# A change to a kernel

A Trainium2 kernel in raw Bass. Each change is traced through the code before it is run; then its result is given, and at the end why.

## The inputs

From the reference program:

~~~python
D_MODEL = 1024
BATCH = 1
SEQ = 512
DEPTH = 1
NSA_HEADS = 16
NSA_KV_GROUPS = 2
NSA_HEADS_PER_GROUP = NSA_HEADS // NSA_KV_GROUPS
NSA_HEAD_DIM = 64
CMP_BLOCK = 32
CMP_STRIDE = 16
CMP_HIDDEN = 256
SLC_BLOCK = 64
SLC_TOPN = 16
WINDOW = 512
Q_BLOCK = 128
ROPE_THETA = 500000.0
ROPE_DIM = NSA_HEAD_DIM // 4
FORCED_SCORE = 1.0e4
RET_HEADS = 8
RET_KEY_DIM = 64
RET_VAL_DIM = 128
RET_CHUNK = 128
RET_ROPE_THETA = 10000.0
D_FF = 2816
EPS = 1e-6
GN_EPS = 1e-5
NEG_INF = -1e30
NSA_Q_W = NSA_HEADS * NSA_HEAD_DIM
NSA_KV_W = NSA_KV_GROUPS * NSA_HEAD_DIM
NSA_GATE_W = 3 * NSA_HEADS
RET_QK_W = RET_HEADS * RET_KEY_DIM
RET_V_W = RET_HEADS * RET_VAL_DIM
IN_WIDTHS = (NSA_Q_W, NSA_KV_W, NSA_KV_W, NSA_KV_W, NSA_KV_W, NSA_KV_W, NSA_KV_W,
             NSA_GATE_W, RET_QK_W, RET_QK_W, RET_V_W, RET_V_W, 2 * D_MODEL)
D_IN = sum(IN_WIDTHS)
CHUNK = 64
D_MIX = D_MODEL
DIFF_HEADS = 4
DIFF_QK_DIM = 64
DIFF_V_DIM = 2 * DIFF_QK_DIM
DIFF_WIDTH = DIFF_HEADS * DIFF_V_DIM
def setup_inputs(seed=0):
    out = dict(first_inputs(seed))
    for name, value in second_inputs(seed + 1).items():
        if name != "x":
            out[name + "_2"] = value
    return out
def setup_inputs(seed=0):
    import zlib
    import numpy as np
    out = dict(_drawn_inputs(seed))
    spreads = {}
    factors = {'ffn1_norm': 5.458,
     'mix_norm': 4.074,
     'cmp_pos_emb': 3.727,
     'ret_gn_gain': 8.0,
     'ffn2_norm': 7.522,
     'final_norm': 2.933,
     'rel_bias_2': 3.162,
     'ada_b_2': 4.879,
     'norm_g_2': 3.673,
     'diff_q_norm_2': 8.0,
     'diff_k_norm_2': 8.0,
     'diff_lambda_2': 5.944,
     'diff_sub_norm_2': 4.576,
     'mla_q_a_norm_2': 8.0,
     'mla_kv_a_norm_2': 8.0,
     'w_uq_2': 3.551,
     'w_uk_2': 3.914,
     'mla_q_norm_2': 8.0,
     'mla_k_norm_2': 8.0}
    for name, (base, spread) in spreads.items():
        noise = np.random.default_rng([zlib.crc32(name.encode()), seed]).standard_normal(out[name].shape)
        drawn = base * np.exp(spread * noise) if base else spread * noise
        out[name] = __import__('jax').numpy.asarray(drawn.astype(out[name].dtype))
    for name, factor in factors.items():
        out[name] = (out[name] * factor).astype(out[name].dtype)
    return out
~~~

## The kernel

This version passes the check below. Parts that the changes do not touch are left out, as marked.

~~~python
from contextlib import ExitStack
import math
import numpy as np
import concourse.bass as bass
from concourse import mybir
F32 = mybir.dt.float32
F32R = mybir.dt.float32r
BF16 = mybir.dt.bfloat16
I32 = mybir.dt.int32
ALU = mybir.AluOpType
ACT = mybir.ActivationFunctionType
AX = mybir.AxisListType.X
P = 128
S = 512
# ... lines 15 to 51 left out
G_DQ, G_DK, G_SUB, G_QA, G_KVA, G_QN, G_QP, G_KN, G_KP, G_LAM = 48, 49, 50, 51, 53, 54, 55, 56, 57, 58
# ... lines 53 to 81 left out
        seen = np.zeros((P, NCP), np.float32)
# ... lines 83 to 97 left out
def build(nc, A, out):
    ctx = ExitStack()
    with ctx:
        ctx.enter_context(nc.allow_non_contiguous_dma(reason="short vectors of one number a feature"))
        names = {}
        def sem(name):
            if name not in names:
                names[name] = ctx.enter_context(nc.semaphore(name))
            return names[name]
        base = [16512]
        def at(name, shape, dt, offset=None):
# ... lines 109 to 115 left out
        col = at("col", [P, G_END], F32)
# ... lines 117 to 228 left out
        ckr = at("ckr", [P, 2, S], F32, ARENA + 44 * KB)
        c_hi = at("c_hi", [P, 3, S], F32R, ARENA + 48 * KB)
        c_lo = at("c_lo", [P, 3, S], F32R, ARENA + 54 * KB)
        qm = at("qm", [P, 6, S], F32, ARENA + 60 * KB)
        kn = at("kn", [P, 4, S], F32, ARENA + 72 * KB)
# ... lines 234 to 248 left out
        mod_dram = nc.dram_tensor("mod_scratch", [3 * D], F32, kind="Internal").ap()
        bias_dram = nc.dram_tensor("bias_scratch", [4, S, S], F32, kind="Internal").ap()
        bank = [ctx.enter_context(nc.psum_tensor(f"bank{i}", [P, S], F32)) for i in range(4)]
# ... lines 252 to 257 left out
        first_slab, first_acc = {}, {}
# ... lines 259 to 261 left out
        def stage(name, items, accs):
            first_slab[name] = len(slabs)
            first_acc[name] = n_acc[0]
# ... lines 265 to 313 left out
        stage("zg", [cols_slab(wz, (Z_G + c, Z_G + c + 256)) for c in (512, 768, 0, 256)], 8)
# ... lines 315 to 318 left out
        spare = (first_slab["zg"] + 1) % 2
        WH, WL = -32 + 8 * spare, -16 + 8 * spare
        part = lambda name, kb, dt=F32R: at(name, [P, S], dt, ARENA + kb * KB)[:, :]
        q_hi = [part(f"q_hi{h}", kb) for h, kb in enumerate((24, 40, WH, WL))]
        k_hi = [part(f"k_hi{h}", kb) for h, kb in enumerate((26, 42, WH + 2, WL + 2))]
        q_rope = [part(f"q_rope{h}", kb) for h, kb in enumerate((28, 44, WH + 4, WL + 4))]
        kp_hi = [part(f"kp_hi{h}", kb) for h, kb in enumerate((30, 56, WH + 6, WL + 6))]
        KP_AT = (48, 50, 58, 94)
        kp = [part(f"kp{h}", kb, F32) for h, kb in enumerate(KP_AT)]
        kp_lo = [part(f"kp_lo{h}", kb) for h, kb in enumerate(KP_AT)]
        q_lo = at("q_lo", [P, 4, S], F32R, ARENA + 60 * KB)
        k_lo = at("k_lo", [P, 4, S], F32R, ARENA + 72 * KB)
        acc_after = []
        for i, name in enumerate(names_in_order):
            s1 = first_slab[names_in_order[i + 1]] if i + 1 < len(names_in_order) else len(slabs)
            a1 = first_acc[names_in_order[i + 1]] if i + 1 < len(names_in_order) else n_acc[0]
            ns = s1 - first_slab[name]
            acc_after += [first_acc[name] + (a1 - first_acc[name]) // ns * (j + 1) for j in range(ns)]
# ... lines 337 to 345 left out
        acc_full, acc_free = sem("acc_full"), sem("acc_free")
# ... lines 347 to 352 left out
        VECS = [(g, rows_of(v)) for g, v in (
# ... lines 354 to 356 left out
            (G_QN, A["mla_q_norm_2"][0, 0:128]), (G_KN, A["mla_k_norm_2"][0, 0:128]))]
        VECS += [(G_GN, A["ret_gn_gain"][0]), (G_LAM + 4, rows_of(A["mla_q_a_norm_2"][0]))]
        HALF_VECS = [(G_DQ, row_of(A["diff_q_norm_2"][0])), (G_DK, row_of(A["diff_k_norm_2"][0])),
                     (G_QP, row_of(A["mla_q_norm_2"][0, 128:192])), (G_KP, row_of(A["mla_k_norm_2"][0, 128:192])),
# ... lines 361 to 387 left out
        def _(sp):
# ... lines 389 to 394 left out
            count = {}
            early, late = {}, {}
            for i in range(10):
                src = qT[:, i, :] if i < 8 else kv_s[:, i - 8, :]
                tile = i if i < 8 else i + 2
                (late if tile % 2 else early).setdefault(first_slab["qk"] + tile // 2, []).append((src, 8, first_acc["qk"] + tile + 1))
            for i in range(8):
                (late if i % 2 else early).setdefault(first_slab["rqk"] + i // 2, []).append(((rq, rk)[i // 4][:, i % 4, :], 32, first_acc["rqk"] + i + 1))
            late[first_slab["cq"] + 1] = [(ckr[:, 1, :], 32, first_acc["cq"] + 4)]
            late[first_slab["uq"]] = [(qm[:, j, :], 32, first_acc["uq"] + j + 1) for j in (4, 5)]
            def swap_halves(src, half, evacuated):
                r = count.get("swaps", 0)
                count["swaps"] = r + 1
                sp.wait_ge(acc_free, evacuated)
# ... lines 409 to 415 left out
            for s, (parts, kt, w) in enumerate(slabs):
# ... lines 417 to 443 left out
                if s == first_slab["qk"] + 1:
                    sp.wait_ge(acc_full, first_acc["qk"])
# ... lines 446 to 457 left out
                if s == first_slab["zg"] + 1:
# ... lines 459 to 479 left out
                if s == first_slab["zg"] + 2:
# ... lines 481 to 490 left out
                if s == first_slab["ffn2_up0"] + 2:
                    sp.wait_ge(acc_full, first_acc["ffn2_up0"])
# ... lines 493 to 499 left out
            sp.wait_ge(sem("out_stored"), 32 * NT)
        @block.gpsimd
        def _(pool):
            def weigh(u):
                hp, t, br = UNITS[u]
                pool.wait_ge(sem("sum_ready"), attended(u))
                for i, b in enumerate(branches(br)):
                    p_, g0 = Pm[u % 2][:, 0, span(t, i)], 6 * hp + 1 + b
                    ins = pool.tensor_scalar(p_, p_, mstat[:, u % 2, 8 * i + 6:8 * i + 7], gates[:, t, g0:g0 + 1], ALU.mult, ALU.mult)
                ins.then_inc(sem("p_ready"), 1)
# ... lines 510 to 515 stand in the diff
                pool.wait_ge(sem(f"bias_landed{t}"), 16 * (i // 4 + 1))
                pool.wait_ge(sem("p_ready"), attended(U0 + 13 + i))
                pool.tensor_add(bias[:, t, :], bias[:, t, :], hidden[t]).then_inc(sem("bias_ready"), 1)
        count = {}
        def tick(ins, name):
            ins.then_inc(sem(name), 1)
            count[name] = count.get(name, 0) + 1
            return count[name]
        UNITS2 = [(kind, h, t) for kind in (1, 0) for h in range(4) for t in range(NT)]
        eps_sum = lambda v: col[:, G_MOD + v - 16:G_MOD + v - 15]
# ... lines 526 to 536 stand in the diff
            def split_next():
                s = slab_at[0]
                if s >= len(slabs):
                    return
                slab_at[0] += 1
                act.wait_ge(s_raw[s % 2], landed[s])
                if s >= 2:
                    act.wait_ge(acc_full, acc_after[s - 2])
                n = slabs[s][1] * slabs[s][2]
                act.activation(w_hi[s % 2][:, 0:n], w_raw[s % 2][:, 0:n], ACT.Copy).then_inc(s_hi, 1)
            def each_slab(name, tile_work, per_slab, first=0):
                a = first_acc[name]
# ... lines 549 to 556 left out
            def square(n, k):
                act.wait_ge(acc_free, first_acc[(None, "ffn1_down1", "wout", "ffn2_down1")[n]] + k + 1)
# ... lines 559 to 565 left out
                if n == 3:
                    act.activation(xg[:, k, :], x[:, k, :], ACT.Copy, scale=col[:, G_OUT + k:G_OUT + k + 1]).then_inc(sem("xg_ready"), 1)
            def high(n, k):
                act.wait_ge(acc_free, first_acc[("xT", "ffn1_down1", "wout")[n]] + k + 1)
                g = (G_F1, G_MIX, G_F2)[n] + k
                act.activation(h_hi[:, k, :], x[:, k, :], ACT.Copy, scale=col[:, g:g + 1]).then_inc(sem("h_hi_ready"), 1)
# ... lines 572 to 596 left out
            def split_h():
                for k in range(KD):
                    act.wait_ge(sem("hn_ready"), k + 1)
                    act.activation(h_hi[:, k, :], hn[k % 4][:, :], ACT.Copy).then_inc(sem("h_hi_ready"), 1)
                    if k == 3:
                        split_next()
            def norm_square(src):
                q = count.get("ssq", 0)
# ... lines 605 to 616 left out
            act.activation(xstat[:, 2, 0:1], col[:, G_EPS:G_EPS + 1], ACT.Copy)
# ... lines 618 to 622 left out
            for k in range(4, KD):
                act.wait_ge(sem("x_full"), k - 3)
                act.activation(h_hi[:, k, :], bank[k][:, :], ACT.Copy, scale=col[:, G_F1 + k:G_F1 + k + 1]).then_inc(sem("h_hi_ready"), 1)
# ... lines 626 to 634 left out
            def ffn(f, n):
                def gate(i, a):
                    if f == "ffn2" and a < first_acc["ffn2_down0"]:
                        prepare(i)
                    if i % 2 == 0:
                        m = count.get("act_gate", 0)
                        act.wait_ge(acc_free, a + 1)
                        tick(act.activation(silu[m % 2][:, :], silu[m % 2][:, :], ACT.Silu), "act_gate")
                for half in range(2):
                    each_slab(f"{f}_up{half}", gate, 2, 1 - half)
                    if f == "ffn2" and half:
                        for i in range(KD):
                            split_next()
                            tile_done(n)(i, first_acc["ffn2_down1"] + i)
# ... lines 649 to 675 left out
            def vg(i, a):
                act.wait_ge(sem("rst_ready"), 1)
                act.wait_ge(acc_full, a + 1)
# ... lines 679 to 693 left out
            def evac(u, n, maps):
# ... lines 695 to 697 left out
                act.activation(PTm[u % 2][:, 0:maps, 0:n], turned[:, 0:maps, 0:n], ACT.Copy).then_inc(sem("pt_evac"), 1)
# ... lines 699 to 706 left out
            def evac1(u):
# ... lines 708 to 712 left out
                act.activation(pTc[:, t, :, :].rearrange("p j q -> p (j q)"), bank[4][:, :], ACT.Copy).then_inc(sem("pt_evac"), 1)
# ... lines 714 to 722 left out
            def pair_moments(p):
# ... lines 724 to 726 left out
                for h in (2 * p, 2 * p + 1):
                    act.activation(ro[:, h, :], bank[6 + h % 2][:, :], ACT.Copy).then_inc(sem("r_o"), 1)
            def value_rows(i, a):
                s, t = i // 4, i % 4
                act.wait_ge(acc_full, a + 1)
                act.wait_ge(acc_free, a)
                if s:
                    act.wait_ge(sem("rv_ready"), i - 3)
                for e in range(4):
                    ins = act.activation(rv[:, t, s * 512 + e * P:s * 512 + e * P + P], bank[a % 4][:, e * P:e * P + P], ACT.Copy,
                                         scale=col[:, G_RST + t:G_RST + t + 1], accum_out=rsum[:, t, e:e + 1])
                ins.then_inc(acc_free, 1)
# ... lines 739 to 741 left out
            def rg(i, a):
                if i < 3:
                    pair_moments(1 + i)
                if i:
                    act.wait_ge(acc_free, a)
# ... lines 747 to 751 left out
            rg(RH, first_acc["merge"])
            def merge(i, a):
                if i % 2 == 0:
                    j = i // 2
                    act.wait_ge(acc_free, a + 1)
# ... lines 757 to 763 left out
            def bias_out(t):
# ... lines 765 to 767 left out
                act.activation(bout[t % 2][:, :], bank[6 + t % 2][:, :], ACT.Copy, scale=1.0 / SCALE).then_inc(sem("bias_out"), 1)
# ... lines 769 to 782 left out
            def latent_squares(i, a):
                if i == 0:
                    act.wait_ge(acc_free, cq0 + 3)
                    norm_square(cqt[:, 0, :])
                    norm_square(ckr[:, 0, :])
# ... lines 788 to 794 left out
                if i == 4:
                    act.wait_ge(acc_free, dq0 + 4)
# ... lines 797 to 799 left out
            def key_squares(i, a):
                if i == 0:
                    act.wait_ge(acc_free, dq0 + 6)
                    for j in range(2):
                        norm_square(dk[:, j, :])
                    norm_square(ckr[:, 1, :])
                    signs_to(29)
            def query_squares(i, a):
                if i == 0:
                    act.wait_ge(acc_free, uq0 + 4)
                    for h in (0, 2, 1, 3):
                        norm_square(qm[:, h, :])
                    signs_to(32)
            def rest_squares(i, a):
                if i == 0:
                    bias_out(14)
                    bias_out(15)
                    act.wait_ge(acc_free, dkb0 + 2)
                    for j in range(2, 4):
                        norm_square(dk[:, j, :])
                    act.wait_ge(sem("rope_done"), 22)
                    for j in range(4, 6):
                        norm_square(qm[:, j, :])
                if i == 7:
# ... lines 824 to 837 stand in the diff
                    act.wait_ge(sem("rst_ready"), 2)
                if i == 7:
                    exps(U0, 1, S, 1, -1.0)
                act.wait_ge(acc_full, a + 1)
                act.wait_ge(acc_free, a)
                s, t = i // 4, i % 4
                act.activation(dv[:, t, s * 256:(s + 1) * 256], bank[a % 4][:, 0:256], ACT.Copy, scale=col[:, G_RST + t:G_RST + t + 1]).then_inc(acc_free, 1)
                if i == 4:
# ... lines 846 to 852 stand in the diff
            each_slab("uq", key_squares, 6)
            each_slab("dkb", query_squares, 2)
            each_slab("ukv", rest_squares, 8)
            each_slab("dv", diff_values, 4)
            def head_out(i):
                act.wait_ge(sem("pv_done"), attended(U0 - 1) + 4 * i + 4)
                act.activation((latent_out + diff_out)[i], bank[6 + i % 2][:, :], ACT.Copy).then_inc(sem("o_free"), 1)
            for v in range(len(UNITS2)):
# ... lines 861 to 869 stand in the diff
            act.wait_ge(sem("o_free"), 16)
            for h in range(4):
                norm_square(diff_out[h])
            def zg(i, a):
                if i == 0:
                    act.wait_ge(sem("eps_in"), 1)
                    norm_sqrt(26, 2, slice(0, P), 1.0 / 128, 0.0)
                act.wait_ge(acc_free, a + 1)
                act.activation(gate_out[i % 2][:, :], gate_out[i % 2][:, :], ACT.Silu).then_inc(sem("zg_ready"), 1)
                for b in range(2 * i, min(2 * i + 2, N_ROWS)):
                    dst = osb[:, b // 2, b % 2 * 512:b % 2 * 512 + 512]
                    act.wait_ge(sem("row_full"), b + 1)
                    act.activation(dst, row_bank(b)[:, :], ACT.Copy).then_inc(sem("row_out"), 1)
            each_slab("zg", zg, 2)
            each_slab("wout2", nothing, 2)
        @block.tensor
        def _(pe):
# ... lines 887 to 892 left out
            def open_acc():
                a = acc_at[0]
                if a >= 4:
                    pe.wait_ge(acc_free, a - 3)
                return bank[a % 4]
            def close_acc(ins):
                ins.then_inc(acc_full, 1)
# ... lines 900 to 916 left out
            def first_tiles(wh, wl, places, src, ready, between=None):
                o = [open_acc()]
                a = acc_at[0] + 1
                pe.wait_ge(acc_free, a - 3)
# ... lines 921 to 943 left out
                if n:
                    pe.wait_ge(sem("nstd"), n)
                pe.matmul(bank[5][:, :], ones, (sqsum_w if n == 2 else sqsum)[:, :], start=True, stop=True).then_inc(sem("nmm"), 1)
            def norm_sum(weights, quarter, start, stop, again=False):
                q = count.get("smm", 0)
                pe.wait_ge(sem("ssq"), q + 1)
                r = slice(32 * quarter, 32 * quarter + 32)
                ins = pe.matmul(bank[5][r, :], weights, nsq[q % 4][:, :], start=start, stop=stop)
                if not again:
                    tick(ins, "smm")
# ... lines 954 to 963 stand in the diff
                    tick(pe.matmul(wide_bank(j)[:, :], pick[:, c:c + 1].to_broadcast([P, P]), rs_rows[quarter // 2][:, :], start=True, stop=True), "wide_full")
                    return
                for i in range(2):
                    c = 32 * quarter + row + i
                    ins = pe.matmul(wide_bank(j)[64 * i:64 * i + 64, :], ident[r, c:c + 1].to_broadcast([32, 64]), rs[r, :], start=True, stop=True)
                tick(ins, "wide_full")
            pe.wait_ge(sem("ident_landed"), 16)
            pe.wait_ge(sem("f1_landed"), 16)
            pe.transpose(bank[6][:, 0:KD], vrow[G_F1:G_F1 + KD, :], ident[0:KD, 0:KD]).then_inc(sem("cols_full"), 1)
            for k in range(KD):
# ... lines 974 to 984 left out
            def opening_tiles():
# ... lines 986 to 989 left out
                for i in range(2):
                    pe.wait_ge(acc_free, acc_at[0] + i - 3)
# ... lines 992 to 1067 left out
            for half in range(2):
                wh, wl = use_slab()
                for t in range(NT):
                    if half == 0:
                        pe.wait_ge(acc_free, a0 + t - 3)
# ... lines 1073 to 1164 left out
            pe.wait_ge(acc_free, first_acc["rqk"])
# ... lines 1166 to 1219 left out
            for half in range(2):
                a0 = acc_at[0]
                for part in range(2):
                    wh, wl = use_slab()
                    for t in range(NT):
                        if part == 0:
                            pe.wait_ge(acc_free, a0 + t - 3)
                        tokens = slice(t * P, (t + 1) * P)
                        for k in range(4):
                            ins = mm3(bank[(a0 + t) % 4][:, :], (h_hi[:, 4 * part + k, tokens], h_lo[:, 4 * part + k, tokens]),
                                      (wh[:, k, :], wl[:, k, :]), part + k == 0, part * k == 3)
                        if part:
                            close_acc(ins)
                        if half:
                            r_step(4 * part + t)
# ... lines 1235 to 1279 left out
            def bias_four():
# ... lines 1281 to 1283 left out
                for _ in range(4):
# ... lines 1285 to 1291 left out
                    if g % 4 == 3:
                        for part in range(3):
                            for q in range(4):
                                b = i - 3 + q
                                ins = pe.matmul(bank[6 + t % 2][32 * q:32 * q + 32, :], step_w[3 * (b % 2) + part][:, 16 - 16 * second:48 - 16 * second],
                                                step_of(b)[:, :], start=second + part == 0, stop=second == 1 and part == 2)
                                if part == 2:
                                    ins.then_inc(sem("bmm"), 1)
            slot_at = [0]
            def beside():
                slot = slot_at[0]
                slot_at[0] += 1
                if slot == 4:
# ... lines 1305 to 1307 left out
                for _ in range(FOURS.get(slot, 0) - 1):
                    bias_four()
                if slot in (6, 7, 8):
                    widen(1, slot // 8, 0)
                if slot == 9:
                    for j in range(4):
                        norm_sum(sum_pair(0), j, True, False)
                if slot == 13:
# ... lines 1316 to 1319 left out
                if slot == 17:
                    for h in (0, 2, 1, 3):
                        norm_sum(sum_row(4 + h % 2), h // 2, False, False)
                if slot == 21:
                    for j in range(2, 4):
                        norm_sum(sum_pair(1), j, False, False)
                    for i in range(2):
                        norm_sum(sum_pair(2), i, False, True)
                    pe.wait_ge(sem("rs_ready"), 4)
                    pe.wait_ge(sem("wide_used"), 3)
                    for t in range(NT):
                        ins = pe.matmul(bank[4][:, t:t + 1], rsx[0:1, t * P:(t + 1) * P], ones[0:1, 0:1], start=True, stop=True)
                    ins.then_inc(sem("rst_full"), 1)
                if slot == 25:
                    for h in (0, 2, 1, 3):
# ... lines 1335 to 1346 stand in the diff
                    pe.wait_ge(sem("pick_spread"), 2)
                pe.wait_ge(sem("wide_used"), n)
                both = pick_wide[:, quarter % 2, 2 * (j % 2):2 * (j % 2) + 2, :].rearrange("p r n -> p (r n)")
                tick(pe.matmul(wide_bank(n)[:, :], both, rs_rows[quarter // 2][:, :], start=True, stop=True), "wide_full")
            between = lambda: bias_four if FOURS.get(slot_at[0], 0) else None
            bias_four()
            bias_four()
            big_norm(3)
            bias_four()
            bias_four()
            for s in range(5):
# ... lines 1358 to 1375 left out
            wh, wl = use_slab()
            cc = (c_hi[:, 2:3, :], c_lo[:, 2:3, :])
            for j in range(4):
                feature_tile(wh, wl, 0, 1, slice(j * P, (j + 1) * P), cc)
                beside()
            for t in range(NT):
                token_tile(wh, wl, 1, cc, t, 512, 1)
                beside()
            def scores2(v):
                kind, h, t = UNITS2[v]
                u, q = U0 + v, slice(UNITS2[v][2] * P, UNITS2[v][2] * P + P)
# ... lines 1387 to 1394 stand in the diff
                if kind == 0:
                    for i in range(2):
                        r = slice(64 * i, 64 * i + 64)
                        ins = pe.matmul(b[i][:, :], dq[r, h, q], dk[r, h, :], start=True, stop=True)
                else:
                    pe.matmul(b[0][:, :], q_hi[h][:, q], k_hi[h], start=True, stop=False)
                    pe.matmul(b[0][:, :], q_hi[h][:, q], k_lo[:, h, :], start=False, stop=False)
                    pe.matmul(b[0][:, :], q_lo[:, h, q], k_hi[h], start=False, stop=False)
                    pe.matmul(b[0][:, :], q_rope[h][:, q], kp_hi[h], start=False, stop=False)
                    ins = pe.matmul(b[0][:, :], q_rope[h][:, q], kp_lo[h], start=False, stop=True)
                ins.then_inc(sem("s_full"), 1)
            def values2(v):
                kind, h, t = UNITS2[v]
                u, i = U0 + v, v // 4
                pe.wait_ge(sem("pt_evac"), u + 1)
                if t == 0:
                    pe.wait_ge(sem("o_free"), 8 + i - 1)
                o = bank[6 + i % 2][:, t * P:(t + 1) * P]
                for b in range(NT):
                    ins = pe.matmul(o, (dv, vm)[kind][:, b, h * P:(h + 1) * P], PTm[u % 2][:, 0, b * P:(b + 1) * P], start=b == 0, stop=b == NT - 1)
                ins.then_inc(sem("pv_done"), 1)
            for s in range(2):
                wh, wl = use_slab()
                for t in range(NT):
                    if (s, t) == (1, NT - 1):
# ... lines 1420 to 1426 stand in the diff
                    scores2(v + 2)
# ... lines 1428 to 1433 stand in the diff
            pe.wait_ge(sem("pt_evac"), U0 + len(UNITS2))
            def token_rows(b):
                if b >= 2:
                    pe.wait_ge(sem("row_out"), b - 1)
                for m in range(4):
                    o = row_bank(b)[:, m * P:(m + 1) * P]
                    ins = pe.transpose(o, x[:, 4 * (b % 2) + m, b // 2 * P:(b // 2 + 1) * P], ident)
                ins.then_inc(sem("row_full"), 1)
            for i in range(KD):
                if i % 2 == 0:
# ... lines 1444 to 1454 left out
                if i == 2:
                    pe.wait_ge(sem("sstd"), 4)
                    widen(3, 0, 0)
                    widen(3, 1, 0)
                if i in (4, 5):
                    widen(3, i - 2, 0)
                for b in range(2 * i, min(2 * i + 2, N_ROWS)):
                    token_rows(b)
            for half in range(2):
                a0 = acc_at[0]
                for part in range(2):
                    wh, wl = use_slab()
                    for t in range(NT):
                        if part == 0:
                            pe.wait_ge(acc_free, a0 + t - 3)
                        if (half, part, t) == (0, 0, 0):
                            pe.wait_ge(sem("z_ready"), 4)
                        tokens = slice(t * P, (t + 1) * P)
                        for k in range(4):
                            m = Z_ORDER[4 * part + k]
                            if (half, part, t) == (0, 1, 0):
                                pe.wait_ge(sem("z_ready"), 5 + k)
                            ins = mm3(bank[(a0 + t) % 4][:, :], (z_hi[:, m, tokens], z_lo[:, m, tokens]), (wh[:, k, :], wl[:, k, :]),
                                      part == 0 and k == 0, part == 1 and k == 3)
                        if part:
                            close_acc(ins)
        @block.vector
        def _(dve):
            def done(ins, name="dve_seq"):
                dve.wait_ge(sem(name), tick(ins, name))
            acc_at = [0]
            def take():
                a = acc_at[0]
                acc_at[0] += 1
                dve.wait_ge(acc_full, a + 1)
                return bank[a % 4]
            def free(ins, n=1):
                ins.then_inc(acc_free, n)
            freed = lambda: dve.wait_ge(acc_free, acc_at[0])
            low_at = [0]
            def weights_low(quarter=None):
# ... lines 1496 to 1500 left out
                if quarter is not None and quarter < 3:
                    own = slice(quarter * n // 4, (quarter + 1) * n // 4)
                    dve.tensor_sub(w_lo[s % 2][:, own], w_raw[s % 2][:, own], w_hi[s % 2][:, own])
                    return
                low_at[0] += 1
                if quarter is not None:
                    own = slice(3 * n // 4, n)
                    dve.tensor_sub(w_lo[s % 2][:, own], w_raw[s % 2][:, own], w_hi[s % 2][:, own]).then_inc(s_lo, 1)
# ... lines 1509 to 1514 left out
            def scale_rows(dst, t, n):
                free(dve.tensor_scalar(dst, take()[:, 0:n], col[:, G_RST + t:G_RST + t + 1], None, ALU.mult))
            def low(n, k):
                g = (G_F1, G_MIX, G_F2)[n] + k
                dve.wait_ge(sem("h_hi_ready"), n * KD + k + 1)
                tick(dve.scalar_tensor_tensor(h_lo[:, k, :], x[:, k, :], col[:, g:g + 1], h_hi[:, k, :], ALU.mult, ALU.subtract), "h_ready")
            def add_square(n, k):
                s_, t_ = (sq_w, sqsum_w) if n == 2 else (sq, sqsum)
                dve.wait_ge(sem("dve_seq"), count.get("dve_seq", 0))
# ... lines 1524 to 1540 left out
            def final_tile(k):
                done(dve.scalar_tensor_tensor(x[:, k, :], x[:, k, :], col[:, G_FIN + k:G_FIN + k + 1], rsf[:, :], ALU.mult, ALU.mult))
# ... lines 1543 to 1545 left out
            def final_norm():
# ... lines 1547 to 1550 left out
                for k in range(KD):
# ... lines 1552 to 1554 left out
                    tick(dve.scalar_tensor_tensor(hn[k % 4][:, :], std[:, :], col[:, G_MOD + k:G_MOD + k + 1], xg[:, k, :], ALU.mult, ALU.add), "hn_ready")
# ... lines 1556 to 1564 left out
            def rope(src, cos, sin, dsts):
                r = swap_of(count.get("rope_done", 0))
                other = swap_buf(r)[:, :]
                done(dve.tensor_mul(tmp[:, :], src, cos))
                dve.wait_ge(sem(f"swap_landed{r % 2}"), 64 * (r // 2 + 1))
                done(dve.tensor_mul(other, other, sin))
                for i, (dst, q) in enumerate(dsts):
                    ins = dve.tensor_add(dst, tmp[q[0]:q[1], :], other[q[0]:q[1]])
# ... lines 1573 to 1586 left out
            def scaled(dst, src, g, name="dve_seq"):
                j = count.get("wide_used", 0)
                dve.wait_ge(sem("wide_full"), j + 1)
                done(dve.scalar_tensor_tensor(dst, src, col[:, g:g + 1], wide_bank(j)[:, :], ALU.mult, ALU.mult), "wide_used")
            def split_latent(k):
                scaled(tmp[:, :], cqt[:, k, :] if k < 2 else ckr[:, 0, :], G_QA + k)
# ... lines 1593 to 1606 left out
            for k in range(4, KD):
                dve.wait_ge(sem("h_hi_ready"), k + 1)
                tick(dve.scalar_tensor_tensor(h_lo[:, k, :], bank[k][:, :], col[:, G_F1 + k:G_F1 + k + 1], h_hi[:, k, :], ALU.mult, ALU.subtract), "h_ready")
# ... lines 1610 to 1619 left out
            def modulate(i):
# ... lines 1621 to 1624 left out
                if i >= 2:
                    dve.wait_ge(sem("ada_used"), i - 1)
                    tick(dve.scalar_tensor_tensor(half, ada_w[i % 3][:, :], sc_f[:, i // 2:i // 2 + 1], half, ALU.mult, ALU.add), "ada_used")
                else:
                    tick(dve.tensor_scalar(half, ada_w[i % 3][:, :], sc_f[:, 0:1], None, ALU.mult), "ada_used")
            def prepare(m):
# ... lines 1631 to 1644 left out
                if m == 2:
                    a0, a1, a2, a3 = (z[:, :] for z in ang)
                    done(dve.tensor_scalar(a0, posb, cst[:, C_MISC + 1:C_MISC + 2], None, ALU.mult))
                    done(dve.tensor_scalar(a1, a0, 1.0 / (2 * math.pi), None, ALU.mult))
                    done(dve.tensor_scalar(a1, a1, 12582912.0, None, ALU.add))
                    done(dve.tensor_scalar(a1, a1, 12582912.0, None, ALU.subtract))
                    for part in TURN:
                        done(dve.scalar_tensor_tensor(a0, a1, -part, a0, ALU.mult, ALU.add))
                    done(dve.tensor_scalar(a1, a0, math.pi / 2, None, ALU.add))
                    done(dve.tensor_scalar(a2, a1, math.pi, -2 * math.pi, ALU.is_gt, ALU.mult))
# ... lines 1655 to 1662 left out
                if m == 4:
                    dve.wait_ge(sem("dcol_full"), 1)
                    done(dve.tensor_copy(dcol[:, :], bank[4][:, 0:4]))
                    done(dve.tensor_scalar(dsig[:, :], bank[4][:, 0:4], 0.5, None, ALU.mult))
                    for q in range(4):
                        r = slice(32 * q, 32 * q + 1)
                        done(dve.scalar_tensor_tensor(dsig[r, :], bank[4][r, 4:8], 0.5, dsig[r, :], ALU.mult, ALU.add))
                    done(dve.memset(wf[:, :], 0.0))
                    done(dve.memset(wsig[:, :], 0.0))
                    done(dve.tensor_scalar(tsig[:, :], thr[:, :], -1.0, 0.5, ALU.mult, ALU.add))
# ... lines 1673 to 1687 left out
                if m == 5:
# ... lines 1689 to 1691 left out
                    done(dve.tensor_scalar(col[:, G_SUB:G_SUB + 1], col[:, G_SUB:G_SUB + 1], 1.0 - LAM_INIT, None, ALU.mult))
# ... lines 1693 to 1703 left out
            def ffn(f, n):
                for half in range(2):
                    for m in range(HALF_F):
                        i = count.get("hid_ready", 0)
# ... lines 1708 to 1726 left out
                    for m in range(KD):
                        free(dve.scalar_tensor_tensor(x[:, m, :], take()[:, :], 0.5, x[:, m, :], ALU.mult, ALU.add))
# ... lines 1729 to 1748 left out
            for j in range(12):
# ... lines 1750 to 1756 left out
                if j == 5:
                    dve.wait_ge(sem("mod_full"), 1)
                    done(dve.tensor_add(col[:, G_MOD:G_MOD + 16], bank[7][:, 32:48], col[:, G_ADAB:G_ADAB + 16]))
                    done(dve.scalar_tensor_tensor(col[:, G_MOD + 8:G_MOD + 16], col[:, G_MOD + 8:G_MOD + 16], 1.0, col[:, G_N2:G_N2 + 8], ALU.add, ALU.mult), "mod_ready")
# ... lines 1761 to 1791 left out
            def gelu_in():
# ... lines 1793 to 1795 left out
                done(dve.tensor_scalar(gl[0][:, :], gl[0][:, :], 0.044715, 1.0, ALU.mult, ALU.add))
                done(dve.tensor_mul(gl[0][:, :], gl[0][:, :], hid[:, :]), "gelu_in")
            def gelu_out():
                dve.wait_ge(sem("gelu_tanh"), 1)
                done(dve.scalar_tensor_tensor(hid[:, :], gl[1][:, :], 1.0, hid[:, :], ALU.add, ALU.mult), "hid_cmp_ready")
            def hidden_rows():
                dve.wait_ge(sem("hidT_full"), 1)
                for i in range(2):
                    turned = bank[7][:, 256:512].rearrange("p (c i g n) -> p c i g n", c=2, i=2, g=2)[:, :, i, :, 0:NCMP]
                    done(dve.tensor_scalar(hidT[:, :, i, :, 0:NCMP], turned, 0.5, None, ALU.mult), "dve_seq" if i else "hidT_ready")
# ... lines 1806 to 1877 left out
            def weigh_second(u):
                hp, t, br = UNITS[u]
                dve.wait_ge(sem("sum_ready"), attended(u))
                for i, b in enumerate(branches(br)):
                    p_, g1 = Pm[u % 2][:, 1, span(t, i)], 6 * hp + 4 + b
                    ins = dve.tensor_scalar(p_, p_, mstat[:, u % 2, 8 * i + 7:8 * i + 8], gates[:, t, g1:g1 + 1], ALU.mult, ALU.mult)
# ... lines 1884 to 1887 left out
            for u in range(U0):
# ... lines 1889 to 1905 left out
                elif u - 3 in FULL_AT and FULL_AT[u - 3]:
# ... lines 1907 to 1909 left out
                elif u - 4 in FULL_AT and FULL_AT[u - 4]:
# ... lines 1911 to 1936 left out
            def centre(i):
# ... lines 1938 to 1941 left out
                tick(dve.scalar_tensor_tensor(v, rsum[:, t, :].unsqueeze(2).to_broadcast([P, 4, P]), -1.0 / P, v, ALU.mult, ALU.add), "rv_ready")
# ... lines 1943 to 1965 left out
            def spread_scale(half):
                dve.wait_ge(sem("r_wide"), half + 1)
                for q in range(4):
                    h = 4 * half + q
                    dve.wait_ge(sem("r_o"), h + 1)
                    done(dve.scalar_tensor_tensor(ro[:, h, :], ro[:, h, :], col[:, G_GN + h:G_GN + h + 1], bank[4 + q][:, :], ALU.mult, ALU.mult), "r_scaled")
# ... lines 1972 to 2023 left out
            def spread(what, i):
                if what == "k":
                    j = count.get("wide_used", 0)
                    dve.wait_ge(sem("wide_full"), j + 1)
                    done(dve.scalar_tensor_tensor(kp[i], ckr[:, 1, :], col[:, G_KP:G_KP + 1], wide_bank(j)[:, :], ALU.mult, ALU.mult))
                    scaled(kn[:, i, :], kn[:, i, :], G_KN)
                elif what == "q":
                    scaled(qm[:, i, :], qm[:, i, :], G_QN)
                else:
                    scaled(qm[:, 4 + i, :], qm[:, 4 + i, :], G_QP)
            def low_part(h, i):
                own, other = (slice(64 * e, 64 * e + 64) for e in (h % 2, 1 - h % 2))
                dve.wait_ge(sem("head_hi"), 4 * h + i + 1)
                if i == 0:
                    ins = dve.tensor_sub(q_lo[:, h, :], qm[:, h, :], q_hi[h])
                elif i == 1:
                    ins = dve.tensor_sub(k_lo[:, h, :], kn[:, h, :], k_hi[h])
                elif i == 2:
                    ins = dve.tensor_sub(q_rope[h][other, :], qm[own, 4 + h // 2, :], q_rope[h][own, :])
                else:
                    ins = dve.tensor_sub(kp_lo[h], kp[h], kp_hi[h])
                tick(ins, "head_split")
            def evacuate(dst, t=None):
                slot = slot_at[0]
                slot_at[0] += 1
                for _ in range(STEPS_BEFORE.get(slot, 0)):
# ... lines 2050 to 2052 left out
                elif slot < 10 or slot in (16, 17):
# ... lines 2054 to 2058 left out
                if slot == 3:
                    dve.wait_ge(sem("nstd"), 4)
                    done(dve.reciprocal(rsf[:, :], rsf[:, :]))
                if slot == 4:
                    rope(ckr[:, 1, :], cosM, sinM, [(ckr[:, 1, :], (0, P))])
                if slot == 5:
                    inverse(2)
                if 6 <= slot < 9:
                    split_latent(slot - 6)
                if slot in (9, 15):
                    final_tile(0 if slot == 9 else 6)
                    final_tile(1 if slot == 9 else 7)
                if 10 <= slot < 14:
                    final_tile(slot - 8)
                if slot in (16, 17):
                    rope(qm[:, slot - 12, :], cosM, sinM, [(qm[:, slot - 12, :], (0, P))])
                if slot == 21:
                    dve.wait_ge(sem("rst_full"), 2)
                    done(dve.tensor_copy(col[:, G_RST:G_RST + NT], bank[4][:, 0:NT]), "rst_ready")
                if slot == 26:
                    inverse(3)
                if slot == 27:
# ... lines 2081 to 2087 stand in the diff
                    for i in range(4):
                        low_part(slot - 30, i)
                for _ in range(STEPS_BEHIND.get(slot, 0)):
                    steps_two()
                if slot in (1, 3, 5, 7, 9, 15, 17, 25):
                    weights_low()
            dve.wait_ge(sem("trig_ready"), 1)
            dve.wait_ge(acc_full, cq0)
            for j in range(2):
                evacuate(cqt[:, j, :])
            for j in range(2):
                evacuate(ckr[:, j, :])
            for j in range(6):
                evacuate((dq, dk)[j // 4][:, j % 4, :])
            for j in range(6):
                evacuate(qm[:, j, :])
# ... lines 2104 to 2106 left out
            for j in range(4):
                evacuate(kn[:, j, :])
# ... lines 2109 to 2113 left out
            def peaks2(v):
                kind, h, t = UNITS2[v]
                u = U0 + v
                if kind == 0:
                    dve.wait_ge(sem("bias_ready"), v - 15)
                add = hidden[t] if kind else bias[:, t, :]
                dve.wait_ge(sem("s_full"), u + 1)
                ins = neg_scores(u, 0, S, add, (SCALE, MLA_SCALE)[kind])
                if UNITS2[v - 1][0] == 0 and v >= 16:
                    lam_sums(v - 1)
                if kind == 0:
                    ins = neg_scores(u, 1, S, add, SCALE)
                tick(ins, "nm_ready")
            def lam_sums(v):
# ... lines 2128 to 2130 left out
                done(dve.reciprocal(mstat[:, u % 2, 6:7], mstat[:, u % 2, 5:6]))
                tick(dve.tensor_scalar(mstat[:, u % 2, 7:8], mstat[:, u % 2, 6:7], sum0, neglam, ALU.mult, ALU.mult), "sum_ready")
                tick(dve.tensor_scalar(eps_sum(v), sum0, P * EPS, sum0, ALU.mult, ALU.mult), "dve_seq")
            def weigh2(v):
                kind = UNITS2[v][0]
                u = U0 + v
                p0 = Pm[u % 2][:, 0, :]
                if kind == 0:
                    dve.wait_ge(sem("sum_ready"), attended(u))
                    tick(dve.scalar_tensor_tensor(p0, Pm[u % 2][:, 1, :], mstat[:, u % 2, 7:8], p0, ALU.mult, ALU.add), "p_ready")
                    return
# ... lines 2142 to 2148 stand in the diff
                if 9 <= v <= 16:
                    d = (dq, dk)[(v - 1) % 2][:, (v - 1) // 2 - 4, :]
                    scaled(d, d, (G_DQ, G_DK)[(v - 1) % 2])
                if v + 2 < len(UNITS2):
# ... lines 2153 to 2160 stand in the diff
                if 8 <= v < 12:
                    weights_low(v - 8)
            weights_low()
            scale_tile(gate_out[0][:, :])
            inverse(4)
            for i, m in enumerate(Z_ORDER):
                if 3 <= i < 7:
                    scaled(diff_out[i - 3], diff_out[i - 3], G_SUB)
                if i + 1 < KD:
                    scale_tile(gate_out[(i + 1) % 2][:, :])
# ... lines 2171 to 2198 left out
def kernel(**inputs):
# ... lines 2200 to 2204 left out
    aps = {n: nc.dram_tensor(f"in_{n}", a.shape, mybir.dt.from_np(a.dtype), kind="ExternalInput").ap() for n, a in arrays.items()}
    out = nc.dram_tensor("out", [1, S, D], F32, kind="ExternalOutput").ap()
# ... lines 2207 to 2209 left out
~~~

## The check

Each version is built for the chip and then run in the instruction-level simulator with its race detector on. The run must end, and the outputs must be finite and agree with the reference within bounds. A version can fail by a data race, a semaphore race, a deadlock, NaN or inf, wrong values, a read of memory that it has not written, or a refusal by the build. The simulator fills memory that was never written with NaN and refuses most reads of bytes that still belong to an earlier tile.

## Change 1, to the kernel above

~~~diff
--- before.py
+++ after.py
@@ -510,6 +510,21 @@
             for u in range(U0):
                 if UNITS[u][0] is not None:
                     weigh(u)
+            def low_part(h, i):
+                own, other = (slice(64 * e, 64 * e + 64) for e in (h % 2, 1 - h % 2))
+                pool.wait_ge(sem("head_hi"), 4 * h + i + 1)
+                if i == 0:
+                    ins = pool.tensor_sub(q_lo[:, h, :], qm[:, h, :], q_hi[h])
+                elif i == 1:
+                    ins = pool.tensor_sub(k_lo[:, h, :], kn[:, h, :], k_hi[h])
+                elif i == 2:
+                    ins = pool.tensor_sub(q_rope[h][other, :], qm[own, 4 + h // 2, :], q_rope[h][own, :])
+                else:
+                    ins = pool.tensor_sub(kp_lo[h], kp[h], kp_hi[h])
+                ins.then_inc(sem("late_split"), 1)
+            for h in (2, 3):
+                for i in range(4):
+                    low_part(h, i)
             pool.wait_ge(sem("hidden_ready"), 1)
             for i in range(16):
                 t = i % 4
@@ -526,11 +541,11 @@
         cq0, dq0, uq0, dkb0, ukv0 = (first_acc[n] for n in ("cq", "dqa", "uq", "dkb", "ukv"))
         FIRST_FOURS = 4
         FOURS = {2: 3, 3: 2, 4: 3, 5: 2, 6: 3, 7: 3, 8: 2, 9: 3, 10: 1, 16: 3, 17: 3}
-        WIDE = [("q", 0), ("k", 0), ("qp", 0), ("q", 1), ("k", 1), ("q", 2), ("k", 2), ("qp", 1), ("q", 3), ("k", 3)]
+        WIDE = [("q", 0), ("k", 0), ("qp", 0), ("q", 1), ("k", 1), ("qp", 1), ("q", 2), ("k", 2)]
         sum_row = lambda r: cst[:, C_Z1 + 31 - r:C_Z1 + 63 - r]
         sum_pair = lambda r: cst[:, C_Z2 + 30 - 2 * r:C_Z2 + 62 - 2 * r]
         sum_rope = cst[:, C_ZK - 4:C_ZK + 28]
-        wide_bank = lambda n: bank[4] if n < 3 else bank[6 + (n - 3) % 2] if n < 13 else bank[5] if n < 21 else bank[4 + (n - 21) % 2]
+        wide_bank = lambda n: bank[4] if n < 3 else bank[6 + (n - 3) % 2] if n < 11 else bank[5 - 2 * (n - 11)] if n < 13 else bank[5] if n < 21 else bank[4 + (n - 21) % 2]
         @block.scalar
         def _(act):
             slab_at = [0]
@@ -824,14 +839,18 @@
                     act.wait_ge(acc_free, ukv0 + 4)
                     for h in (0, 2, 1, 3):
                         norm_square(kn[:, h, :])
-            def high_parts(h):
-                e, done_wide = h % 2, (5, 8, 10, 13)[h]
-                own = slice(64 * e, 64 * e + 64)
-                act.wait_ge(sem("wide_used"), max(done_wide, 6 if h == 0 else 11 if h == 2 else 0))
-                act.activation(q_hi[h], qm[:, h, :], ACT.Copy).then_inc(sem("head_hi"), 1)
-                act.activation(k_hi[h], kn[:, h, :], ACT.Copy).then_inc(sem("head_hi"), 1)
-                act.activation(q_rope[h][own, :], qm[own, 4 + h // 2, :], ACT.Copy).then_inc(sem("head_hi"), 1)
-                act.activation(kp_hi[h], kp[h], ACT.Copy).then_inc(sem("head_hi"), 1)
+            def high_part(h, i):
+                own = slice(64 * (h % 2), 64 * (h % 2) + 64)
+                act.wait_ge(sem("wide_used"), (6, 9, 11, 13)[h])
+                if i == 0:
+                    ins = act.activation(q_hi[h], qm[:, h, :], ACT.Copy)
+                elif i == 1:
+                    ins = act.activation(k_hi[h], kn[:, h, :], ACT.Copy)
+                elif i == 2:
+                    ins = act.activation(q_rope[h][own, :], qm[own, 4 + h // 2, :], ACT.Copy)
+                else:
+                    ins = act.activation(kp_hi[h], kp[h], ACT.Copy)
+                ins.then_inc(sem("head_hi"), 1)
             def diff_values(i, a):
                 if i == 0:
                     norm_sqrt(22, 1, slice(0, P), col[:, G_ADAB:G_ADAB + 1])
@@ -846,7 +865,11 @@
                     for b in range(2):
                         act.wait_ge(sem(f"bias_stored{b}"), 128)
                 if i in (4, 5):
-                    high_parts(i - 4)
+                    for part in range(4):
+                        high_part(i - 4, part)
+                if i == 7:
+                    high_part(2, 0)
+                    high_part(2, 1)
             signs_to(7)
             each_slab("cq", latent, 2, 1)
             each_slab("dqa", latent_squares, 2)
@@ -861,9 +884,10 @@
                 if v + 1 < len(UNITS2):
                     exps(U0 + 1 + v, 1, S, 2 - UNITS2[v + 1][0], -1.0)
                 evac(U0 + v, S, 1)
-                if v in (0, 2):
-                    act.wait_ge(acc_full, first_acc["zg"])
-                    high_parts(2 + v // 2)
+                if v < 2:
+                    high_part(2, 2 + v)
+                if 4 <= v < 8:
+                    high_part(3, v - 4)
                 if v >= 5 and v % 4 == 1:
                     head_out(v // 4 - 1)
             head_out(7)
@@ -954,10 +978,10 @@
             def widen(batch, quarter, row, n=1):
                 j = count.get("wide_full", 0)
                 pe.wait_ge(sem("srs"), batch)
-                if j in (1, 2) or 13 <= j < 21:
+                if j in (1, 2):
                     pe.wait_ge(sem("wide_used"), j)
                 elif j >= 3:
-                    pe.wait_ge(sem("wide_used"), 3 if j < 5 else 21 if 21 <= j < 23 else j - 1)
+                    pe.wait_ge(sem("wide_used"), 3 if j < 5 else 11 if 11 <= j < 13 else 21 if 21 <= j < 23 else j - 1)
                 r = slice(32 * quarter, 32 * quarter + 32)
                 if n == 1:
                     c = 32 * (quarter % 2) + row
@@ -1335,12 +1359,14 @@
                         norm_sum(sum_row(4 + h % 2), 2 + h // 2, False, h % 2 == 1)
                 if slot == 28:
                     pe.wait_ge(sem("bias_out"), 16)
-                if 28 <= slot < 33:
+                if 28 <= slot < 32:
                     for what, i in WIDE[2 * slot - 56:2 * slot - 54]:
-                        if what == "qp":
-                            widen(2, i, 4, 2)
-                        else:
-                            widen(2, (0, 2)[what == "k"] + i // 2, 4 + i % 2)
+                        widen_head(what, i)
+            def widen_head(what, i):
+                if what == "qp":
+                    widen(2, i, 4, 2)
+                else:
+                    widen(2, (0, 2)[what == "k"] + i // 2, 4 + i % 2)
             def widen_diff(j):
                 n, quarter = count["wide_full"], j // 2
                 if j == 0:
@@ -1387,8 +1413,10 @@
                 pe.wait_ge(sem("p_exp"), u - 1)
                 if v == 0:
                     pe.wait_ge(acc_free, first_acc["zg"] - 3)
-                if t == 0 and kind:
+                if t == 0 and kind and h < 2:
                     pe.wait_ge(sem("head_split"), 4 * h + 4)
+                elif t == 0 and kind:
+                    pe.wait_ge(sem("late_split"), 4 * h - 4)
                 elif t == 0:
                     pe.wait_ge(sem("wide_used"), 15 + 2 * h)
                 b = score_bank(u)
@@ -1420,7 +1448,7 @@
                         scores2(0)
                     token_tile(wh, wl, KD, (h_hi, h_lo), t, 256)
                     beside()
-            pe.wait_ge(acc_free, first_acc["zg"])
+            pe.wait_ge(acc_free, first_acc["zg"] - 1)
             scores2(1)
             for v in range(len(UNITS2)):
                 if v + 2 < len(UNITS2):
@@ -1428,6 +1456,9 @@
                 turn(U0 + v, NT, 1)
                 if v:
                     values2(v - 1)
+                if v == 1:
+                    widen_head("q", 3)
+                    widen_head("k", 3)
                 if 8 <= v < 16:
                     widen_diff(v - 8)
             values2(len(UNITS2) - 1)
@@ -2081,7 +2112,7 @@
                     dve.wait_ge(sem("sign_ready"), 64)
                     for t in range(NT):
                         done(dve.tensor_scalar(hidden[t], posb, lim[:, t:t + 1], NEG, ALU.is_ge, ALU.mult), "hidden_ready" if t == 3 else "dve_seq")
-                if 28 <= slot < 33:
+                if 28 <= slot < 31:
                     for what, i in WIDE[2 * slot - 56:2 * slot - 54]:
                         spread(what, i)
                 if slot in (30, 31):
@@ -2142,7 +2173,17 @@
                 sums(u, 1)
                 dve.wait_ge(sem("sum_ready"), attended(u))
                 tick(dve.tensor_scalar(p0, p0, mstat[:, u % 2, 6:7], None, ALU.mult), "p_ready")
+            def third_query():
+                scaled(qm[:, 3, :], qm[:, 3, :], G_QN)
+            def third_rope():
+                j = count["wide_used"]
+                dve.wait_ge(sem("wide_full"), j + 1)
+                done(dve.scalar_tensor_tensor(kp[3], ckr[:, 1, :], col[:, G_KP:G_KP + 1], wide_bank(j)[:, :], ALU.mult, ALU.mult))
+            def third_key():
+                scaled(kn[:, 3, :], kn[:, 3, :], G_KN)
             peaks2(0)
+            spread("q", 2)
+            spread("k", 2)
             peaks2(1)
             for v in range(len(UNITS2)):
                 weigh2(v)
@@ -2153,8 +2194,8 @@
                     peaks2(v + 2)
                 elif v + 1 < len(UNITS2):
                     lam_sums(v + 1)
-                if v < 8:
-                    low_part(2 + v // 4, v % 4)
+                if 1 <= v < 4:
+                    (third_query, third_rope, third_key)[v - 1]()
                 if v == 7:
                     for i in range(2):
                         done(dve.tensor_copy(pick_wide[:, i, :, :], pick[:, 32 * i:32 * i + 4].unsqueeze(2).to_broadcast([P, 4, 64])), "pick_spread")
~~~

### Trace

1. The hunks, in order.
- Pool gains `low_part` for h = 2, 3; it waits on `head_hi` and increments the new `late_split`.
- `WIDE` shrinks to 8 entries; `wide_bank(11)` is bank[5], `wide_bank(12)` is bank[3].
- `high_parts` becomes `high_part(h, i)`, waiting `wide_used` ≥ (6, 9, 11, 13)[h].
- `diff_values(7)` issues `high_part(2, 0)` and `high_part(2, 1)`.
- The ACT attention loop issues (2,2), (2,3) at v = 0, 1 and head 3 at v = 4..7; `act.wait_ge(acc_full, first_acc["zg"])` is removed.
- `widen` waits 11 for j = 11, 12.
- PE slots 28..31 widen `WIDE`; `widen_head` is new.
- `scores2` waits `late_split` ≥ 4h − 4 for h ≥ 2.
- PE waits `acc_free` ≥ zg − 1 before `scores2(1)`.
- PE widens ("q",3), ("k",3) at v = 1.
- DVE spreads in slots 28..30 only.
- DVE spreads ("q",2), ("k",2) between `peaks2(0)` and `peaks2(1)`; three `third_*` functions are added.
- The DVE loop swaps `low_part` for `third_*` at v = 1..3.

2. Widen numbering. j = 0..2 are the latent widens. Then j3 q0 (bank 6), j4 k0 (7), j5 qp0 (6), j6 q1 (7), j7 k1 (6), j8 qp1 (7), j9 q2 (6), j10 k2 (7), j11 q3 (5), j12 k3 (3). DVE consumes in the same order, each raising `wide_used` once: 9 after slot 30, 11 after the two spreads, 12 after `third_query`, 13 after `third_key`. `third_rope` reads `wide_bank(12)` after `wide_full` ≥ 13 and ticks only `dve_seq`. The thresholds 6, 9, 11, 13 each cover the last scaled input of the head, and the diff widens still start at 13.

3. Bank reuse in `widen`. j9 waits 8 (j7 consumed, bank 6); j10 waits 9 (j8 consumed, bank 7). j11 and j12 wait 11. The changed condition for 13 ≤ j < 21 has no effect: those go through `widen_diff`, which waits `wide_used` ≥ n itself.

4. Accumulator numbers. Let Z = `first_acc["zg"]`. `each_slab("dv", diff_values, 4)` over two slabs gives accumulators Z−8..Z−1. PE opens the first four with `a0 + t - 3` onto `bank[(a0 + t) % 4]`; `scores2(0)` waits Z−3. The last dv accumulator is Z−1, slot 33, evacuated by ACT in `diff_values(7)`, which raises `acc_free` to Z.

5. Does the weaker wait Z−1 leave a bank unevacuated under `scores2(1)`? It covers accumulators up to Z−2 only. `score_bank` is left out, so which bank u = U0+1 uses is not shown. `scores2(0)` runs while Z−3..Z−1 are open, so its b[0] is bank (Z−4)%4 or a free one; a kind-1 unit writes only `b[0]`. For later units: `scores2(2)` waits `p_exp` ≥ U0+1 and `scores2(3)` waits `p_exp` ≥ U0+2, the latter from `exps(U0 + 1)`, issued on ACT after the evacuation of Z−1. The printed lines do not show a conflict here.

6. j12 writes bank[3] at v = 1, after `scores2(3)`, `turn` and `values2(0)`. `values2(0)` waited `pt_evac` ≥ U0+1, incremented by an ACT copy issued after the dv evacuation. With only kind-1 units running until v = 15, the second score bank of one parity is idle. Whether bank 3 is that idle bank rests on `score_bank`, left out. Its next use, kind 0 at `scores2(16)`, waits `wide_used` ≥ 15, past 13.

7. j11 writes bank[5]. Earlier users are the `norm_sum` writes read by `norm_sqrt` at `diff_values(0)`; `srs` ≥ 2 in `widen` follows that. j13 reuses bank 5 after `wide_used` ≥ 13. Closed.

8. Banks 6 and 7: `values2(0)` writes bank 6 at v = 1; j9 in bank 6 is now read by DVE after `peaks2(0)`. Is that read ordered before? `values2(0)` waits `pt_evac` ≥ U0+1, from `evac(U0)`, which ACT issues after `high_part(2, 0)` waited `wide_used` ≥ 11. Both j9 and j10 are consumed by then.

9. The removed `acc_full` ≥ Z wait. Heads 2 and 3 sit at WH, WL, inside the spare `w_hi`/`w_lo` buffers with `spare = (first_slab["zg"] + 1) % 2`, the parity of the last dv slab, slab zg−1. PE reads it until accumulator Z−1 closes. `diff_values(7)` has a = Z−1 and waits `acc_full` ≥ Z before the new `high_part(2, 0)`, so the removed wait is implied. Pool writes `q_rope[h]` after `head_hi`, downstream of the same wait.

10. Deadlock around `diff_values(7)`. ACT: `exps(U0)` needs `peaks2(0)`; evacuation needs `acc_full` ≥ Z; `high_part(2, 0)` needs `wide_used` ≥ 11. DVE does `peaks2(0)` and both spreads without needing `scores2(1)`; j9, j10 were issued at slot 31, after `wide_used` 8 and 9 from slot 30. `peaks2(0)` needs `scores2(0)`, needing `head_split` ≥ 4 from slot 30. All reachable.

11. Deadlock later. `scores2(8)` is issued at v = 6 and needs `late_split` ≥ 4: `head_hi` ≥ 12 from ACT at v = 1. `high_part(3, 0)` at ACT v = 4 needs 13: `third_key` at DVE v = 3, needing j12 from PE v = 1, itself needing only 11. DVE v = 3 needs `peaks2(5)`, from PE v = 3, needing `p_exp` from earlier ACT trips. `scores2(12)` at PE v = 10 needs `late_split` ≥ 8, from ACT v = 7. `hidden_ready` comes at slot 27, and `bias_ready` is first needed at `peaks2(16)`, after Pool finishes the eight subtractions.

12. Semaphore sources. `head_hi` stays ACT-only, in order 9..16 for (2,0)..(3,3), matching 4h+i+1. `late_split` is Pool-only; `head_split` ends at 8, DVE-only. The waits at 4 come from one in-order source.

13. Pool legality and in-place accesses. All operands are SBUF. i = 0, 1, 3 write float32r views over the bytes they read, at the same partitions. i = 2 has both inputs on `own` and writes `other`: start partitions of the inputs agree. Pool `tensor_sub` into float32r with an output on other partitions is new on this engine; the Trainium skill does not say whether the build accepts it, and its GPSIMD page gives each core its own 16 partitions for ordinary compute. Consecutive Pool instructions touch disjoint buffers (q_lo, k_lo, q_rope, kp_lo), so the unsynchronised-core warning does not bite. `qm[:, 5, :]` is read by Pool for both heads on different halves and by ACT, reads only.

14. In-place overwrite order. Pool writes `q_lo[:, h]` over `qm[:, h]` after ACT's read of it (`head_hi`), which follows DVE's scaling through `wide_used`. `kp[3]` at 94 KB is written by `third_rope`, waited by `done`, before `wide_used` reaches 13.

15. Weighing. No printed line gives a certain fault. The open risks are bank[3] for j12 against an unseen `score_bank`, `scores2(1)` beside the last dv bank, and the Pool float32r write with shifted partitions. The riskiest access that can be traced, `high_part(2, 0)` writing the spare weight buffer, is closed by `act.wait_ge(acc_full, a + 1)` in `diff_values(7)`. The forecast is a pass, with a race the likeliest alternative.

Verdict before the run: it passes the check (chance of passing: 60 in 100).

### Result

The version failed with a data race.

~~~text
RaceCondition: Serialization hazard (Pool instruction with Q7 core 4 writing SBUF partitions 64-79 then Pool instruction with Q7 core 0 writing SBUF partitions 64-79): the earlier instruction is Pool instruction #71 and engine Pool is only synchronized with Pool instructions through #69 when the current instruction issues; two Q7 cores both reading, or both writing, the same 16 SBUF partitions at the same time can corrupt data and hang the Pool engine (seen on trn2 hardware). Make the Pool engine wait for the earlier instruction's completion before it issues the current one.
Earlier instruction:
I-1128 :  PL TensorTensor wait:S[head_hi]>=10 out=[dt.float32r@k_lo_261_set+1024:[[2048, 128], [1, 512]]] in=[dt.float32@kn_219_set+1024:[[2048, 128], [1, 512]], dt.float32r@k_hi2_242_set:[[512, 128], [1, 512]]] op=AluOpType.subtract  update:S[late_split]++1
Current instruction:
I-1130 :  PL TensorTensor wait:S[head_hi]>=11 out=[dt.float32r@q_rope2_246_set+32768:[[512, 64], [1, 512]]] in=[dt.float32@qm_218_set+2560:[[3072, 64], [1, 512]], dt.float32r@q_rope2_246_set:[[512, 64], [1, 512]]] op=AluOpType.subtract  update:S[late_split]++1
~~~

## Trying a fix

The message names two back-to-back writes of Pool: the earlier is `low_part(2, 1)` into `k_lo`, where core 4 has partitions 64-79; the current is `low_part(2, 2)` into `q_rope[2][other, :]`. That operand starts at partition 64, and cores count from the operand's start, so core 0 has 64-79. Pool is synchronized only through #69, not #71, because `pool.wait_ge(sem("head_hi"), ...)` waits for ACT's copies, which do not wait for Pool's subtractions. The new Pool `low_part` brought this in. The full-height `low_part(2, 3)` clashes in reverse. For h = 3 the inputs of part 2 start at 64, so parts 1, 2 and 3 clash on reads. A repair must make Pool wait for each earlier subtraction before the next one issues. `late_split` counts exactly those completions, so one wait behind its increment mends every place.

~~~diff
--- before.py
+++ after.py
@@ -523,4 +523,5 @@
                     ins = pool.tensor_sub(kp_lo[h], kp[h], kp_hi[h])
                 ins.then_inc(sem("late_split"), 1)
+                pool.wait_ge(sem("late_split"), 4 * h + i - 7)
             for h in (2, 3):
                 for i in range(4):
~~~

The wait counts 1 to 8 over the eight subtractions, so none issues before its predecessor completes, and the boundaries into and out of both half-height parts are closed. Only Pool raises `late_split`, and each wait needs only work already issued, so no deadlock follows. The waits also order the increments behind PE's counts of 4 and 8. What remains is a fault hidden so far: `score_bank` is left out, and bank 3 or the weaker `acc_free` wait may still clash. Chance of passing: 84 in 100.

The patched version passed the check.

The run confirms the cause; the patched version was not run on a chip. The patch cures the fault with a real order and keeps the eight subtractions on Pool. It gives up all overlap of Q7 cores between neighbouring subtractions, also between full-height ones such as (2, 0) and (2, 1), or (2, 3) and (3, 0), where each core keeps its own partitions, the buffers are disjoint and no wait was needed. The sentence above that a repair must make Pool wait for each earlier subtraction asks too much: only the four boundaries into and out of (2, 2) and (3, 2) need a wait.

## Why change 1 failed

The deciding rule comes from the message: two Q7 cores must not both write, or both read, the same 16 partitions at once, whatever the bytes. The Trainium skill's "GPSIMD Engine Reference" says consecutive Pool instructions are no barrier between cores.

In the kernel before the change these subtractions ran on DVE, with no Q7 cores involved. The message reports corruption and hangs seen on trn2; a chip was not run.

The trace in hindsight. Step 13 went wrong: "Consecutive Pool instructions touch disjoint buffers (q_lo, k_lo, q_rope, kp_lo), so the unsynchronised-core warning does not bite." It assumed that only shared bytes matter, having just noted an output on `other` partitions and one 16-partition slice per core. It took that slice as fixed, though the cores are counted from the operand's start partition. Listing partitions per instruction would have shown a write that starts at 64 directly after a 128-partition write, with no `late_split` wait on Pool in the printed hunk. Step 15 listed the shifted write as an open risk, yet called an ACT copy the riskiest and forecast a pass. Its sentence "No printed line gives a certain fault" was false: the printed `low_part` on Pool holds the fault.

Step 4 borrowed `a0 + t - 3` from other loops; the dv tiles go through `token_tile`, whose body is not printed. Step 5 counted Z−1 as open while `scores2(0)` runs, but the code calls `scores2(0)` before the last dv `token_tile`, so Z−1 is opened only after it; this did not decide the run. The other open risks, `bank[3]` for j12 and the wait for Z−1, did not show in the patched version, which passed in the simulator only.

To carry over. When operands of nearby Pool compute instructions start on different partitions, list which Q7 core reads and which Q7 core writes each group of 16 partitions. Where two different cores would both read, or both write, the same 16 partitions, or one would touch bytes that the other writes, check that Pool waits for the earlier instruction's completion before it issues the later one. The first two cases count even where the buffers are disjoint.
